# A change to a kernel

A Trainium2 kernel in raw Bass. Each change is traced through the code before it is run; then its result is given, and at the end why.

## The inputs

From the reference program:

~~~python
D_MODEL = 1024
BATCH = 1
SEQ = 256
DEPTH = 1
CONV_WIDTH = 512
CONV_KERNEL = 3
N_HEADS = 8
HEAD_DIM = 64
ATTN_WIDTH = N_HEADS * HEAD_DIM
MOBA_BLOCK = 256
MOBA_TOPK = 3
QUERY_CHUNK = 32
N_GROUPS = 4
EXPERTS_PER_GROUP = 8
N_EXPERTS = N_GROUPS * EXPERTS_PER_GROUP
EXPERT_TOPK = 2
D_EXPERT = 256
LN_EPS = 1e-5
IN_COLS = 3 * CONV_WIDTH + 3 * ATTN_WIDTH + 2 * D_MODEL
SPLITS = [CONV_WIDTH, 2 * CONV_WIDTH, 3 * CONV_WIDTH,
          3 * CONV_WIDTH + ATTN_WIDTH, 3 * CONV_WIDTH + 2 * ATTN_WIDTH,
          3 * CONV_WIDTH + 3 * ATTN_WIDTH, 3 * CONV_WIDTH + 3 * ATTN_WIDTH + D_MODEL]
kernel_name = 'hybrid_conv_moba_hmoe'
_drawn_inputs = setup_inputs
def setup_inputs(seed: int = 0) -> dict:
    key = jax.random.key(seed)
    ks = jax.random.split(key, 16)
    beta = (8.0 * DEPTH) ** -0.25
    nrm = lambda k, shape, sc: jax.random.normal(k, shape, jnp.float32) * sc
    ones = lambda n: jnp.ones((n,), jnp.float32)
    col_scale = jnp.concatenate([
        ones(CONV_WIDTH), ones(CONV_WIDTH), beta * ones(CONV_WIDTH),
        ones(ATTN_WIDTH), ones(ATTN_WIDTH), beta * ones(ATTN_WIDTH), ones(2 * D_MODEL)])
    return {
        'x': nrm(ks[0], (BATCH, SEQ, D_MODEL), 1.0),
        'w_in': nrm(ks[1], (DEPTH, D_MODEL, IN_COLS), D_MODEL ** -0.5) * col_scale,
        'conv_w': nrm(ks[2], (DEPTH, CONV_KERNEL, CONV_WIDTH), CONV_KERNEL ** -0.5),
        'w_out_conv': nrm(ks[3], (DEPTH, CONV_WIDTH, D_MODEL), beta * CONV_WIDTH ** -0.5),
        'w_out_attn': nrm(ks[4], (DEPTH, ATTN_WIDTH, D_MODEL), beta * ATTN_WIDTH ** -0.5),
        'w_o': nrm(ks[5], (DEPTH, D_MODEL, D_MODEL), beta * D_MODEL ** -0.5),
        'ln1_g': 1.0 + nrm(ks[6], (DEPTH, D_MODEL), 0.02),
        'ln1_b': nrm(ks[7], (DEPTH, D_MODEL), 0.02),
        'w_router_group': nrm(ks[8], (DEPTH, D_MODEL, N_GROUPS), D_MODEL ** -0.5),
        'w_router_expert': nrm(ks[9], (DEPTH, D_MODEL, N_EXPERTS), D_MODEL ** -0.5),
        'w_gate': nrm(ks[10], (DEPTH, N_EXPERTS, D_MODEL, D_EXPERT), beta * D_MODEL ** -0.5),
        'w_up': nrm(ks[11], (DEPTH, N_EXPERTS, D_MODEL, D_EXPERT), beta * D_MODEL ** -0.5),
        'w_down': nrm(ks[12], (DEPTH, N_EXPERTS, D_EXPERT, D_MODEL), beta * D_EXPERT ** -0.5),
        'ln2_g': 1.0 + nrm(ks[13], (DEPTH, D_MODEL), 0.02),
        'ln2_b': nrm(ks[14], (DEPTH, D_MODEL), 0.02),
    }
def setup_inputs(seed=0):
    import zlib
    import numpy as np
    out = dict(_drawn_inputs(seed))
    spreads = {}
    factors = {'ln1_b': 2.755, 'ln2_g': 7.51, 'ln2_b': 7.873, 'ln1_g': 2.675}
    for name, (base, spread) in spreads.items():
        noise = np.random.default_rng([zlib.crc32(name.encode()), seed]).standard_normal(out[name].shape)
        drawn = base * np.exp(spread * noise) if base else spread * noise
        out[name] = __import__('jax').numpy.asarray(drawn.astype(out[name].dtype))
    for name, factor in factors.items():
        out[name] = (out[name] * factor).astype(out[name].dtype)
    return out
~~~

## The kernel

This version passes the check below. Parts that the changes do not touch are left out, as marked.

~~~python
import numpy as np
import concourse.bass as bass
from concourse import mybir
from contextlib import ExitStack
F32 = mybir.dt.float32
F32R = mybir.dt.float32r
BF16 = mybir.dt.bfloat16
I32 = mybir.dt.int32
ALU = mybir.AluOpType
ACT = mybir.ActivationFunctionType
AX = mybir.AxisListType
P = 128
SEQ, DM = 256, 1024
TT = SEQ // P
KC = DM // P
CW, AW = 512, 512
CC = CW // P
NH, HD = 8, 64
NG, EPG, DE = 4, 8, 256
NE = NG * EPG
FC = DE // P
QE = 4
NQ = NE // QE
SLOTS = P // QE
NL = NG + NE
EPS = 1e-5
ALPHA = 2.0 ** 0.25
SCALE = HD ** -0.5
MASKED = -1e30
MAX_ROUNDS = NQ + TT * SEQ // SLOTS
N_CONSTS = 12
N_SMALL = 16 * 7
FAR = 1e6
COL_B, COL_C, COL_X, COL_Q, COL_K, COL_V = (CW * i for i in range(6))
COL_GA = 3 * CW + 3 * AW
COL_GB = COL_GA + DM
GRP = 2 * P
NRAW, NSPL = 2, 4
HALF = 512
X1_PARTS = TT
WARM_X, WARM_UNIT, WARM_NORM = 8, 8, 4
WARM_ROUND = 4, 3
def hybrid_block(nc, x, w_in, conv_w, w_out_conv, w_out_attn, w_o, ln1_g, ln1_b,
                 w_router_group, w_router_expert, w_gate, w_up, w_down, ln2_g, ln2_b, out):
    x_v = x[0, :, :].rearrange("(t p) d -> p t d", p=P)
    out_v = out[0, :, :].rearrange("(t p) d -> p t d", p=P)
    win_v = w_in[0, :, :].rearrange("(p k) c -> p k c", k=KC)
    wc_v = w_out_conv[0, :, :].rearrange("(j p) d -> p j d", p=P)
    wa_v = w_out_attn[0, :, :].rearrange("(j p) d -> p j d", p=P)
    wo_v = w_o[0, :, :].rearrange("(j p) d -> p j d", p=P)
    convw_v = conv_w[0, :, :].rearrange("i (j p) -> p j i", p=P)
    gcol_v = ln1_g[0, :].rearrange("(p k) -> p k", k=KC)
# ... lines 53 to 55 left out
    wg_v = w_gate[0, :, :, :].rearrange("e (p k) f -> p e k f", k=KC)
    wu_v = w_up[0, :, :, :].rearrange("e (p k) f -> p e k f", k=KC)
    wd_v = w_down[0, :, :, :].rearrange("e (p j) d -> p e j d", j=FC)
    ctx = ExitStack()
    with ctx:
        def sb(name, shape, dt=F32, where=ctx):
            return where.enter_context(nc.sbuf_tensor(name, shape, dt))
        def sem(name):
            return ctx.enter_context(nc.semaphore(name))
# ... lines 65 to 80 left out
        before = sb("before", [P, P], BF16)
# ... lines 82 to 95 left out
        moments = sb("moments", [P, TT, 2])
        rstd = sb("rstd", [P, TT])
        shift = sb("shift", [P, 1])
# ... lines 99 to 101 left out
        bounds = sb("bounds", [P, 16], I32)
# ... lines 103 to 123 left out
        dn = sb("dn", [P, QE, FC, DM])
# ... lines 125 to 157 left out
        xg = sb("xg", [P, KC, P], where=xg_scope)
        xg_scope.close()
        ys = sb("ys", [P, DM])
# ... lines 161 to 166 left out
        put = sb("put", [P, SEQ])
        sg = sb("sg", [P, DE])
        hs = sb("hs", [P, DE])
        hT = sb("hT", [P, FC, P])
# ... lines 171 to 174 left out
        bank = [ctx.enter_context(nc.psum_tensor(f"bank{i}", [P, HALF], F32)) for i in range(8)]
        gu = [gu0, gu1]
        dn_early = [dn_z, dn_o, dn_x]
        NE_EARLY = len(dn_early)
# ... lines 179 to 181 left out
        small_in = sem("small_in")
        raw_in = [sem(f"raw_in{i}") for i in range(NRAW)]
        ln_in = sem("ln_in")
        gu_in = [sem(f"gu_in{i}") for i in range(2)]
        dn_in = sem("dn_in")
        dn_early_in = sem("dn_early_in")
        ln_row_done = sem("ln_row_done")
        ln2_in = sem("ln2_in")
        ln2_done = sem("ln2_done")
        dn_cols_in = [sem(f"dn_cols_in{i}") for i in range(2)]
        out_done = sem("out_done")
        ident_done = sem("ident_done")
        consts = sem("consts")
        pool_link = sem("pool_link")
        xT_ps = sem("xT_ps")
        xh_done = sem("xh_done")
        xl_done = sem("xl_done")
        hi_done = sem("hi_done")
        lo_done = sem("lo_done")
# ... lines 201 to 223 left out
        shift_done = sem("shift_done")
# ... lines 225 to 236 left out
        routed = sem("routed")
        rank_ps = sem("rank_ps")
        rank_read = sem("rank_read")
        rounds_done = sem("rounds_done")
        y_link = sem("y_link")
        last_normed = sem("last_normed")
        last_done = sem("last_done")
        round_link = sem("round_link")
        bank_free = {b: sem(f"bank_free{b}") for b in (4, 5, 6, 7)}
        pick_done = sem("pick_done")
        xg_ps = sem("xg_ps")
        xg_a = sem("xg_a")
        xg_v = sem("xg_v")
        put_ps = sem("put_ps")
        put_done = sem("put_done")
        gate_ps = sem("gate_ps")
        gu_ps = sem("gu_ps")
        pickw_done = sem("pickw_done")
        sg_done = sem("sg_done")
        hT_ps = sem("hT_ps")
        y_ps = sem("y_ps")
        added = sem("added")
        phase_a = ([("q", 0), ("q", 1), ("k", 0), ("k", 1), ("v", 0), ("v", 1)]
                   + [(n, c) for c in range(CC // 2) for n in ("cc", "cx", "cb")])
        lead = [("ga", 0), ("gb", 0)]
        NA = len(phase_a)
        PB = NA + len(lead)
        JP = KC // 2
        START = {"q": COL_Q, "k": COL_K, "v": COL_V, "cc": COL_C, "cx": COL_X, "cb": COL_B,
# ... lines 266 to 269 left out
        UNITS = 2 * len(sequence)
        U0 = 2 * PB
        UPJ = 8
        UA = 12
        assert U0 % NSPL == 0 and PB % NRAW == 0 and UPJ % NSPL == 0
        def unit(n):
            return sequence[n // 2][0], 2 * sequence[n // 2][1] + n % 2
        def evacuated(n):
            mine = ("q", "k", "v", "cc")
            on_act = unit(n)[0] in mine
            return on_act, sum((unit(m)[0] in mine) == on_act for m in range(n + 1))
        block = ctx.enter_context(nc.Block())
        @block.sync
        def _(sp):
            def load_pair(slot, kind, idx):
# ... lines 285 to 294 left out
                else:
                    for i in range(2):
                        sp.dma_start(dst[:, :, i * P:(i + 1) * P],
                                     wo_v[:, bass.ds(idx * 2 + i, 1), :].rearrange(
                                         "p a (k c) -> p (a k) c", k=KC)).then_inc(s, 16)
            def load_gu(h, q, experts=range(QE), parts=range(2)):
                for c in parts:
                    for e in experts:
                        sp.dma_start(gu[h][:, e, c, :, :],
                                     (wg_v, wu_v)[c][:, bass.ds(q * QE + e, 1), :, :]).then_inc(gu_in[h], 16)
            def load_dn_one(q, e):
                sp.dma_start(dn[:, bass.ds(e, 1), :, :],
                             wd_v[:, bass.ds(q * QE + e, 1), :, :]).then_inc(dn_in, 16)
            def load_dn(q):
                for e in range(QE):
                    load_dn_one(q, e)
            def load_dn_cols(h, q):
                for e in range(QE):
                    sp.dma_start(dn[:, e, :, h * HALF:(h + 1) * HALF],
                                 wd_v[:, q * QE + e, :, h * HALF:(h + 1) * HALF]
                                 ).then_inc(dn_cols_in[h], 16)
            for t in range(TT):
                sp.dma_start(x1[:, t, :], x_v[:, t, :]).then_inc(x_in, 16)
            ahead = [(e, c) for e in range(QE) for c in range(2)]
            for n in range(PB):
                if n >= NRAW:
                    sp.wait_ge(lo_done, 2 * (n - NRAW + 1))
                load_pair(n % NRAW, *sequence[n])
                if n == 1:
                    for dst, src in ((wr[:, :, 0:NG], wrg_v), (wr[:, :, NG:NL], wre_v),
                                     (gcol[:, :], gcol_v), (bcol[:, :], bcol_v),
                                     (convw[:, :, 0], convw_v[:, :, 0]), (convw[:, :, 1], convw_v[:, :, 1]),
                                     (convw[:, :, 2], convw_v[:, :, 2])):
                        sp.dma_start(dst, src, allow_slow_non_contiguous=True).then_inc(small_in, 16)
                if n >= NRAW and n % 3 != 1 and ahead:
                    e, c = ahead.pop(0)
                    sp.dma_start(gu0[:, e, c, :, :], (wg_v, wu_v)[c][:, e, :, :]).then_inc(gu_in[0], 16)
            assert not ahead
            with sp.Fori(0, JP - 1) as j:
# ... lines 334 to 344 left out
            def load_dn_early(i):
                sp.dma_start(dn_early[i][:, :, :], wd_v[:, QE + i, :, :]).then_inc(dn_early_in, 16)
            sp.wait_ge(unit_done, UNITS - 6)
            load_gu(1, 1, [0])
# ... lines 349 to 353 left out
            sp.wait_ge(acc_done, 2 * TT)
            load_gu(1, 1, [2, 3], parts=[1])
            sp.wait_ge(logit_ps, 1)
            load_dn_early(1)
            sp.wait_ge(x1p_done, TT)
            load_dn_early(2)
            sp.wait_ge(rounds_done, 1)
            def through(q):
                return sp.value_load(bounds[0:1, bass.ds(q, 1)], min_val=1, max_val=MAX_ROUNDS)
            over = through(1)
            sp.wait_ge(gate_ps, over)
            load_gu(0, 2, parts=[0])
            sp.wait_ge(y_ps, 2 * over)
            for e in range(NE_EARLY, QE):
                load_dn_one(1, e)
            load_gu(0, 2, parts=[1])
            sp.wait_ge(y_ps, 2 * through(2))
            for i, v in enumerate((ln1_g, ln1_b)):
                sp.dma_start(ln_row[0:1, i, :], v[0:1, :]).then_inc(ln_in, 16)
            load_dn(2)
            def load_quad(h, q):
                sp.wait_ge(gu_ps, through(q - 1))
                load_gu(h, q)
                sp.wait_ge(y_ps, 2 * through(q))
                load_dn(q)
            for q in range(3, NQ - 1):
                load_quad(q % 2, q)
            sp.wait_ge(gu_ps, through(NQ - 2))
            load_gu((NQ - 1) % 2, NQ - 1)
            sp.wait_ge(y_ps, 2 * through(NQ - 1))
            for h in range(2):
                load_dn_cols(h, NQ - 1)
            for t in range(TT):
                for h in range(2):
                    cols = slice(h * HALF, (h + 1) * HALF)
                    if (t, h) == (TT - 1, 1):
                        sp.wait_ge(last_done, 1)
                    else:
                        sp.wait_ge(x1_done, X1_PARTS + 2 * t + h + 1)
                    sp.dma_start(out_v[:, t, cols], result[:, t, cols]).then_inc(out_done, 16)
            sp.wait_ge(out_done, 16 * 2 * TT)
        @block.gpsimd
        def _(pool):
            linked = [0]
            def link(ins):
                linked[0] += 1
                ins.then_inc(pool_link, 1)
                pool.wait_ge(pool_link, linked[0])
            def const(ins):
                ins.then_inc(consts, 1)
# ... lines 404 to 448 left out
            pool.wait_ge(ln2_in, 32)
            for i, v in enumerate((lng, lnb)):
                pool.partition_broadcast(v[:, :], ln_row[0:1, i, :]).then_inc(ln2_done, 1)
            for t in range(TT):
                pool.wait_ge(moment_done, TT + t + 1)
                pool.tensor_tensor(rstd[:, t:t + 1], moments[:, t, 1:2], half_neg[:, 0:1],
                                   ALU.pow).then_inc(rstd_done, 1)
            pool.wait_ge(rstd_done, 2 * TT)
            t = TT - 1
            link(pool.tensor_tensor(shift[:, 0:1], moments[:, t, 0:1], rstd[:, t:t + 1], ALU.mult))
            pool.tensor_scalar(shift[:, 0:1], shift[:, 0:1], -1.0, None,
                               ALU.mult).then_inc(shift_done, 1)
            cols = slice(HALF, DM)
            pool.wait_ge(ln2_done, 2)
            pool.wait_ge(last_normed, 1)
            link(pool.tensor_tensor(result[:, 1, cols], result[:, 1, cols], lng[:, cols], ALU.mult))
            pool.tensor_tensor(result[:, 1, cols], result[:, 1, cols], lnb[:, cols],
                               ALU.add).then_inc(last_done, 1)
        @block.scalar
        def _(act):
            def high(n, j=None):
                pair, s, more = n // 2, n % NSPL, 0 if j is None else j
                if n % 2 == 0:
                    act.wait_ge(raw_in[pair % NRAW], more * 16 * UPJ // NRAW + 32 * (pair // NRAW + 1))
                if n >= NSPL:
                    by_pair = n % 2 == 0 and unit(n - NSPL)[0] == "v"
                    act.wait_ge(unit_done, more * UPJ + n - NSPL + 1 + by_pair)
                act.activation(wh[:, s, :].rearrange("p (k c) -> p k c", k=KC),
                               raw[:, pair % NRAW, :].rearrange("p (k c) -> p k c", k=KC)
                               [:, :, n % 2 * P:(n % 2 + 1) * P], ACT.Copy).then_inc(hi_done, 1)
            def attention(i):
                c = i // 3
                if i % 3 == 0 and 1 <= c <= CC:
                    for j in range(2):
# ... lines 483 to 485 left out
                        act.activation(pT[:, j, :, :],
                                       bank[2 + j][:, 0:3 * P].rearrange("p (b q) -> p b q", b=3),
                                       ACT.Copy).then_inc(pT_done, 1)
                if i % 3 == 0 and c < CC:
                    for j in range(2):
# ... lines 491 to 496 left out
                if i % 3 == 2 and 1 <= c <= CC:
                    act.wait_ge(pv_ps, c)
                    act.activation(oh[:, c - 1, :], bank[6 + (c - 1) % 2][:, 0:SEQ],
                                   ACT.Copy).then_inc(oh_done, 1)
            for b in range(KC // 2):
                act.wait_ge(xT_ps, b + 1)
                act.activation(xh[:, 2 * b:2 * b + 2, :],
                               bank[b][:, :].rearrange("p (k s) -> p k s", k=2),
                               ACT.Copy).then_inc(xh_done, 1)
            for n in range(NSPL):
                high(n)
            for n in range(U0):
# ... lines 509 to 514 left out
                if kind == "q":
                    act.activation(qT[:, c, :], src, ACT.Copy, scale=SCALE).then_inc(evac_a, 1)
                elif kind == "k":
                    act.activation(kT[:, c, :], src, ACT.Copy).then_inc(evac_a, 1)
                elif kind == "v":
                    act.activation(vv[:, n % 2, c // 2 * GRP:(c // 2 + 1) * GRP], src,
                                   ACT.Copy).then_inc(evac_a, 1)
                elif kind == "cc":
                    if c >= 2:
                        act.wait_ge(evac_v, evacuated(n - 4)[1])
                    act.activation(cc_t[:, c % 2, :], src, ACT.Copy).then_inc(evac_a, 1)
                high(n + NSPL)
                if kind == "cb":
                    act.wait_ge(z_done, c + 1)
                    act.activation(zh[:, c, :], z_t[:, :], ACT.Copy).then_inc(zh_done, 1)
            def gates():
                for m in range(2):
                    act.activation(sig[:, m, :], bank[4 + m][:, :], ACT.Sigmoid).then_inc(sig_done, 1)
            def y_high(j, m):
                act.wait_ge(y_done, 2 * j + m + 1)
                act.activation(yh[:, m, :], yt[:, m, :], ACT.Copy).then_inc(yh_done, 1)
            act.wait_ge(unit_done, U0)
            gates()
# ... lines 538 to 547 left out
            for t in range(TT):
                for h in range(2):
                    act.wait_ge(acc_done, 2 * t + h + 1)
                    act.activation(x1[:, t, h * HALF:(h + 1) * HALF], bank[2 * t + h][:, :],
                                   ACT.Copy).then_inc(z_sb[t], 1)
            for b in (4, 5, 6):
                t, g = (b - 4) // 2, b % 2
                act.wait_ge(x1T_ps, b - 3)
                act.activation(x1T[:, g * KC // 2:(g + 1) * KC // 2, t * P:(t + 1) * P],
                               bank[b][:, :].rearrange("p (k s) -> p k s", s=P),
                               ACT.Copy).then_inc(bank_free[b], 1)
            act.wait_ge(neg_mean_done, 1)
            for t in range(TT):
                act.wait_ge(z_sb[t], 2)
                act.activation(x1p[:, t, :, :], x1[:, t, :].rearrange("q (p k) -> q k p", k=KC), ACT.Identity,
                               scale=rstd[:, t:t + 1], bias=neg_mean[:, t:t + 1]).then_inc(x1p_done, 1)
            def take_gathered(n):
                act.wait_ge(xg_ps, 2 * n - 1)
                for k in range(KC // 2):
                    ins = act.activation(xg[:, k, :], bank[4][:, k * P:(k + 1) * P], ACT.Identity,
                                         scale=gcol[:, k:k + 1], bias=bcol[:, k:k + 1])
                ins.then_inc(xg_a, 1)
            def compute(n):
                act.wait_ge(gu_ps, n)
                act.activation(sg[:, :], bank[6][:, 0:DE], ACT.Sigmoid).then_inc(sg_done, 1)
                act.wait_ge(put_ps, n)
                act.activation(put[:, :], bank[7][:, SEQ:2 * SEQ], ACT.Copy).then_inc(put_done, 1)
                act.wait_ge(hT_ps, n)
                act.activation(hT[:, :, :], bank[7][:, 0:SEQ].rearrange("p (j s) -> p j s", j=FC),
                               ACT.Copy).then_inc(bank_free[7], 1)
                act.wait_ge(y_ps, 2 * n - 1)
                act.activation(ys[:, 0:HALF], bank[4][:, :], ACT.Copy).then_inc(bank_free[4], 1)
            act.wait_ge(gexp_in, 1)
            act.activation(e_out, e_in, ACT.Exp).then_inc(gexp_done, 1)
            take_gathered(1)
            act.wait_ge(rounds_done, 1)
            last = act.value_load(bounds[0:1, NQ + 1:NQ + 2], min_val=NQ - 1, max_val=MAX_ROUNDS)
            act.wait_ge(pickw_done, TT)
            with act.Fori(0, last) as c:
                compute(c + 1)
                take_gathered(c + 2)
            compute(last + 1)
            act.wait_ge(shift_done, 1)
            act.activation(result[:, 1, HALF:DM], bank[3][:, :], ACT.Identity, scale=rstd[:, 1:2],
                           bias=shift[:, 0:1]).then_inc(last_normed, 1)
        @block.vector
        def _(dve):
            linked = [0]
            def link(ins):
                linked[0] += 1
                ins.then_inc(dve_link, 1)
                dve.wait_ge(dve_link, linked[0])
            def low(n, j=None):
                pair, s, more = n // 2, n % NSPL, 0 if j is None else j
                dve.wait_ge(hi_done, more * UPJ + n + 1)
                dve.tensor_tensor(wl[:, s, :].rearrange("p (k c) -> p k c", k=KC),
                                  raw[:, pair % NRAW, :].rearrange("p (k c) -> p k c", k=KC)
                                  [:, :, n % 2 * P:(n % 2 + 1) * P],
                                  wh[:, s, :].bitcast(F32).rearrange("p (k c) -> p k c", k=KC),
                                  ALU.subtract).then_inc(lo_done, 1)
            def attention(i):
                c = i // 3
                if i % 3 == 0 and c < CC:
# ... lines 611 to 618 left out
                    for j in range(2):
                        dve.wait_ge(score_sb, 2 * c + j + 1)
                        dve.tensor_reduce(nmax[:, j, 0:1], sc[:, j, 0, :], AX.X, ALU.max, negate=True)
                        dve.tensor_reduce(nmax[:, j, 1:2], sc[:, j, 1:3, :], AX.XY, ALU.max,
                                          negate=True).then_inc(nmax_done, 1)
                if i % 3 == 1 and c < CC:
                    dve.wait_ge(exp_done, 2 * c + 2)
# ... lines 626 to 677 left out
            def y_chunk(j, m):
                dve.wait_ge(unit_done, UPJ * j + U0 + m + 1)
                dve.wait_ge(sig_done, 2 * j + m + 1)
                dve.tensor_tensor(sig[:, m, :], sig[:, m, :], bank[6 + m][:, :],
                                  ALU.mult).then_inc(y_link, 1)
                dve.wait_ge(y_link, 2 * j + m + 1)
                dve.tensor_tensor(yt[:, m, :], sig[:, m, 0:SEQ], sig[:, m, SEQ:2 * SEQ],
                                  ALU.add).then_inc(y_done, 1)
            def y_low(j, m):
                dve.wait_ge(yh_done, 2 * j + m + 1)
                dve.tensor_tensor(yl[:, m, :], yt[:, m, :], yh[:, m, :].bitcast(F32),
                                  ALU.subtract).then_inc(yl_done, 1)
# ... lines 690 to 700 left out
            def variance(t):
                link(dve.bn_aggr(moments[:, t, :], stats[:, t, :, :]))
                dve.tensor_scalar(moments[:, t, 1:2], moments[:, t, 1:2], EPS, None,
                                  ALU.add).then_inc(moment_done, 1)
# ... lines 705 to 713 left out
            dve.tensor_copy(x1T[:, KC // 2:KC, P:2 * P],
                            bank[7][:, :].rearrange("p (k s) -> p k s", s=P)).then_inc(bank_free[7], 1)
            dve.wait_ge(rstd_done, 2)
            dve.scalar_tensor_tensor(neg_mean[:, :], moments[:, :, 0], -1.0, rstd[:, :],
# ... lines 718 to 723 left out
            link(ins)
            def over(v, n):
                return v.unsqueeze(2).to_broadcast([P, TT, n])
            def first_max(v, key, n, top, eq, hot, scratch, op=ALU.is_equal):
                link(dve.tensor_reduce(top, v, AX.X, ALU.max))
                for t in range(TT):
                    ins = dve.scalar_tensor_tensor(eq[:, t, :], v[:, t, :], top[:, t:t + 1], key,
                                                   ALU.is_ge, ALU.mult)
                link(ins)
                link(dve.tensor_reduce(scratch, eq, AX.X, ALU.max))
                link(dve.tensor_tensor(hot, eq, over(scratch, n), op))
# ... lines 735 to 761 left out
            rf, ri = rounds_f[0:1, :, :], rounds_i[0:1, 0, 0:NQ]
            dve.tensor_reduce(rf[:, 0, NQ:2 * NQ], counts, AX.X, ALU.max).then_inc(rank_read, 1)
            link(dve.tensor_scalar(rank[:, :, :], rank[:, :, :], -FAR, None, ALU.add))
            def pick_slots(quad):
                for t in range(TT):
                    dve.tensor_tensor(pick[:, t, :, :],
                                      slot_id[:, :].unsqueeze(1).to_broadcast([P, QE, SLOTS]),
                                      rank[:, t, bass.ds(quad * QE, QE)].unsqueeze(2).to_broadcast(
                                          [P, QE, SLOTS]), ALU.is_equal).then_inc(pick_done, 1)
            pick_slots(0)
            link(dve.tensor_scalar(ri, rf[:, 0, NQ:2 * NQ], float(SLOTS - 1), None, ALU.add))
# ... lines 773 to 783 left out
            dve.tensor_scalar(bounds[0:1, NQ + 1:NQ + 2], rf[:, 3, 2 * NQ - 1:2 * NQ], -1.0, None, ALU.add)
            dve.tensor_copy(bounds[0:1, 0:NQ + 1], rf[:, 3, NQ - 1:2 * NQ]).then_inc(rounds_done, 1)
            def take_gathered(n):
                dve.wait_ge(xg_ps, 2 * n)
                for k in range(KC // 2, KC):
                    ins = dve.tensor_scalar(xg[:, k, :], bank[5][:, k % 4 * P:(k % 4 + 1) * P],
                                            gcol[:, k:k + 1], bcol[:, k:k + 1], ALU.mult, ALU.add)
                ins.then_inc(xg_v, 1)
# ... lines 792 to 799 left out
            link(dve.tensor_tensor(comb[:, :, :], comb[:, :, :], part, ALU.add))
            def weigh_slots(n, quad):
                dve.wait_ge(pick_done, 2 * n)
                for t in range(TT):
                    dve.tensor_tensor(pickw[:, t, :, :], pick[:, t, :, :],
                                      comb[:, t, bass.ds(quad * QE, QE)].unsqueeze(2).to_broadcast(
                                          [P, QE, SLOTS]), ALU.mult).then_inc(pickw_done, 1)
                dve.tensor_scalar(rank[:, :, bass.ds(quad * QE, QE)], rank[:, :, bass.ds(quad * QE, QE)],
                                  float(-SLOTS), None, ALU.add).then_inc(round_link, 1)
            def compute(c, coming):
                dve.wait_ge(round_link, 2 * c + 1)
                dve.wait_ge(pickw_done, 2 * c + 2)
                pick_slots(coming)
                dve.wait_ge(sg_done, c + 1)
                dve.tensor_tensor(hs[:, :], sg[:, :], bank[6][:, 0:DE],
                                  ALU.mult).then_inc(round_link, 1)
                dve.wait_ge(round_link, 2 * c + 2)
                dve.tensor_tensor(hs[:, :], hs[:, :], bank[6][:, DE:2 * DE],
                                  ALU.mult).then_inc(bank_free[6], 1)
                dve.wait_ge(y_ps, 2 * c + 2)
                dve.tensor_copy(ys[:, HALF:DM], bank[5][:, :]).then_inc(bank_free[5], 1)
            weigh_slots(1, 0)
            dve.wait_ge(rounds_done, 1)
            total = dve.value_load(bounds[0:1, NQ:NQ + 1], min_val=NQ, max_val=MAX_ROUNDS)
            last = dve.value_load(bounds[0:1, NQ + 1:NQ + 2], min_val=NQ - 1, max_val=MAX_ROUNDS)
            with dve.Fori(0, last) as c:
                coming = dve.value_load(quad_of[0:1, bass.ds(c + 1, 1)], min_val=0, max_val=NQ - 1)
                compute(c, coming)
                take_gathered(c + 2)
                weigh_slots(c + 2, coming)
            compute(last, NQ - 1)
            dve.wait_ge(added, 4 * total + 2)
            for t in range(TT):
                dve.bn_stats(stats[:, t, 0, :], bank[2 * t][:, :])
            for t in range(TT):
                dve.wait_ge(added, 4 * total + 3 + t)
                link(dve.bn_stats(stats[:, t, 1, :], bank[2 * t + 1][:, :]))
                variance(t)
            dve.wait_ge(ln2_done, 2)
            for t in range(TT):
                halves = [(h, slice(h * HALF, (h + 1) * HALF)) for h in range(2 - t)]
                for h, cols in halves:
                    ins = dve.scalar_tensor_tensor(result[:, t, cols], bank[2 * t + h][:, :], moments[:, t, 0:1],
                                                   lng[:, cols], ALU.subtract, ALU.mult)
                link(ins)
                dve.wait_ge(rstd_done, TT + t + 1)
                for h, cols in halves:
                    dve.scalar_tensor_tensor(result[:, t, cols], result[:, t, cols], rstd[:, t:t + 1],
                                             lnb[:, cols], ALU.mult, ALU.add).then_inc(x1_done, 1)
        @block.tensor
        def _(pe):
            def low_words(n):
                s = n % NSPL
                return (wh[:, s, :].rearrange("p (k c) -> p k c", k=KC),
                        wl[:, s, :].rearrange("p (k c) -> p k c", k=KC))
            def product(dst, n, ks, high_in, low_in):
                h, l = low_words(n)
                for i, k in enumerate(ks):
                    if n == 0 and k % 2 == 0:
                        pe.wait_ge(xl_done, k // 2 + 1)
                    for w, v in ((h, high_in), (h, low_in), (l, high_in)):
                        mm = pe.matmul(dst, w[:, k, :], v[:, i, :], start=(i == 0 and w is h and v is high_in),
                                       stop=(i == len(ks) - 1 and w is l))
                return mm
            def seed(over_zeros):
                for t in range(TT):
                    for h in range(2):
                        mm = pe.matmul(bank[2 * t + h][:, :], alpha_i[:, :],
                                       (x1n if over_zeros else x1)[:, t, h * HALF:(h + 1) * HALF],
                                       start=not over_zeros, stop=True, skip_group_check=True)
                        if over_zeros:
                            mm.then_inc(added, 1)
            def attention(i):
                c = i // 3
# ... lines 874 to 882 left out
                if i % 3 == 0 and c < CC:
# ... lines 884 to 888 left out
                    for j in range(2):
                        hp = slice(HD * j, HD * (j + 1))
                        pe.matmul(bank[j][:, P:3 * P], qT[hp, c, P:SEQ], kT[hp, c, :],
                                  start=True, stop=True).then_inc(score_ps, 1)
                if i % 3 == 2 and 1 <= c <= CC:
                    d = c - 1
# ... lines 895 to 904 left out
                    mm.then_inc(pv_ps, 1)
            def stay_warm(n, b=7):
                for _ in range(n):
                    pe.matmul(bank[b][:, 0:P], ident[:, :], ident[:, :], start=True, stop=True)
# ... lines 909 to 918 left out
            for n in range(U0):
# ... lines 920 to 930 left out
                if n < 2 * NA:
                    if n >= 2:
                        on_act, count = evacuated(n - 2)
                        pe.wait_ge(evac_a if on_act else evac_v, count)
                    dst = bank[4 + n % 2][:, 0:SEQ]
                else:
                    on_act, count = evacuated(2 * NA - 1 - (n == 2 * NA))
                    if c < 2 and kind == "ga":
                        pe.wait_ge(evac_a if on_act else evac_v, count)
                    half = 0 if kind == "ga" else 1
                    dst = bank[4 + n % 2][:, half * SEQ:(half + 1) * SEQ]
# ... lines 942 to 954 left out
            def branches(j, m):
                pe.wait_ge(lo_done, UPJ * j + U0 + m + 1)
                product(bank[6 + m][:, 0:SEQ], U0 + m, range(CC), zh, zl)
                product(bank[6 + m][:, SEQ:2 * SEQ], U0 + m, range(CC, KC), oh, ol).then_inc(unit_done, 1)
            def merge(j, m, at, final=False):
                n = U0 + at + m
                pe.wait_ge(lo_done, UPJ * j + n + 1)
# ... lines 962 to 996 left out
            def transpose_tile(t):
                pe.wait_ge(z_sb[t], 2)
                for k in range(KC):
                    mm = pe.transpose(bank[4 + 2 * t + k // 4][:, (k % 4) * P:(k % 4 + 1) * P],
                                      x1[:, t, k::KC], ident[:, :])
                    if k % 4 == 3:
                        mm.then_inc(x1T_ps, 1)
            def logits(t, g):
                pe.wait_ge(bank_free[4 + 2 * t + g], 1)
                for k in range(g * KC // 2, (g + 1) * KC // 2):
                    mm = pe.matmul(bank[4][:, t * NL:(t + 1) * NL], x1T[:, k, t * P:(t + 1) * P],
                                   wr[:, k, 0:NL], start=(k == 0), stop=(k == KC - 1), skip_group_check=True)
                return mm
# ... lines 1010 to 1027 left out
            pe.matmul(bank[5][:, TT * NE:(TT + 1) * NE], ones_b[:, :], second,
                      start=False, stop=True).then_inc(rank_ps, 1)
            def gather(c):
                pe.wait_ge(pick_done, 2 * c + 2)
                for k in range(KC):
                    for t in range(TT):
                        mm = pe.matmul(bank[4 + k // 4][:, (k % 4) * P:(k % 4 + 1) * P], x1p[:, t, k, :],
                                       pick[:, t, :, :].rearrange("p e s -> p (e s)"),
                                       start=(t == 0), stop=(t == TT - 1))
                    if k % 4 == 3:
                        mm.then_inc(xg_ps, 1)
            pe.wait_ge(rank_read, 1)
            pe.wait_ge(x1p_done, TT)
            gather(0)
            pe.wait_ge(rounds_done, 1)
            def dn_loaded(q):
                pe.wait_ge(dn_in, 16 * (QE * (q + 1) - (NE_EARLY if q >= 1 else 0)))
                if q == 1:
                    pe.wait_ge(dn_early_in, 16 * NE_EARLY)
            def dn_of(q, e):
                return dn_early[e] if q == 1 and e < NE_EARLY else dn[:, e, :, :]
            def quad(q, first, half, loads, in_columns):
                    w = gu[half]
                    end = pe.value_load(bounds[0:1, q + 1:q + 2], min_val=1, max_val=MAX_ROUNDS)
                    with pe.Fori(first, end) as c:
                        pe.wait_ge(xg_a, c + 1)
                        pe.wait_ge(bank_free[6], c + 1)
                        pe.wait_ge(gu_in[half], 2 * QE * 16 * loads)
                        passes = [slice(0, 1), slice(1, 2)] if q == 0 else [slice(0, 2)]
                        for part in passes:
                            for k in range(KC):
                                if k == KC // 2:
                                    pe.wait_ge(xg_v, c + 1)
                                for e in range(QE):
                                    g = slice(SLOTS * e, SLOTS * (e + 1))
                                    mm = pe.matmul(bank[6][g, part.start * DE:part.stop * DE], xg[:, k, g],
                                                   w[:, e, part, k, :],
                                                   start=(k == 0), stop=(k == KC - 1), skip_group_check=True)
                            mm.then_inc(gu_ps if part.stop == 2 else gate_ps, 1)
                        pe.wait_ge(bank_free[7], c + 1)
                        pe.wait_ge(pickw_done, 2 * c + 2)
                        for t in range(TT):
                            mm = pe.transpose(bank[7][:, SEQ + t * P:SEQ + (t + 1) * P],
                                              pickw[:, t, :, :].rearrange("p e s -> p (e s)"), ident[:, :])
                        mm.then_inc(put_ps, 1)
                        stay_warm(WARM_ROUND[0], 5)
                        pe.wait_ge(bank_free[6], c + 2)
                        pe.wait_ge(put_done, c + 1)
                        for j in range(FC):
                            mm = pe.transpose(bank[7][:, j * P:(j + 1) * P], hs[:, j::FC],
                                              ident[:, :])
                        mm.then_inc(hT_ps, 1)
                        stay_warm(WARM_ROUND[1], 5)
                        pe.wait_ge(bank_free[7], c + 2)
                        for h in range(2):
                            if in_columns:
                                pe.wait_ge(dn_cols_in[h], QE * 16)
                            elif h == 0:
                                dn_loaded(q)
                            for j in range(FC):
                                for e in range(QE):
                                    g = slice(SLOTS * e, SLOTS * (e + 1))
                                    mm = pe.matmul(bank[4 + h][g, :], hT[:, j, g],
                                                   dn_of(q, e)[:, j, h * HALF:(h + 1) * HALF],
                                                   start=(j == 0), stop=(j == FC - 1))
                            mm.then_inc(y_ps, 1)
                        for h in range(2):
                            pe.wait_ge(bank_free[4 + h], c + 2)
                            for t in range(TT):
                                pe.matmul(bank[2 * t + h][:, :], put[:, t * P:(t + 1) * P],
                                          ys[:, h * HALF:(h + 1) * HALF], start=False, stop=True,
                                          skip_group_check=True).then_inc(added, 1)
                        gather(c + 1)
                    return end
            begin = 0
            for q in range(NQ):
                begin = quad(q, begin, q % 2, q // 2 + 1, q == NQ - 1)
                if q == 4:
                    pe.wait_ge(x1_done, X1_PARTS)
                    seed(True)
_INS = ['x', 'w_in', 'conv_w', 'w_out_conv', 'w_out_attn', 'w_o', 'ln1_g', 'ln1_b',
        'w_router_group', 'w_router_expert', 'w_gate', 'w_up', 'w_down', 'ln2_g', 'ln2_b']
def kernel(**inputs):
# ... lines 1111 to 1116 left out
    for name in _INS:
        a = _np.ascontiguousarray(inputs[name])
        arrays[f"in_{name}"] = a
        args.append(nc.dram_tensor(f"in_{name}", a.shape, _mybir.dt.from_np(a.dtype),
                                   kind="ExternalInput").ap())
    args.append(nc.dram_tensor("out_0", (1, SEQ, DM), _mybir.dt.float32, kind="ExternalOutput").ap())
# ... lines 1123 to 1126 left out
~~~

## The check

Each version is built for the chip and then run in the instruction-level simulator with its race detector on. The run must end, and the outputs must be finite and agree with the reference within bounds. A version can fail by a data race, a semaphore race, a deadlock, NaN or inf, wrong values, a read of memory that it has not written, or a refusal by the build. The simulator fills memory that was never written with NaN and refuses most reads of bytes that still belong to an earlier tile. The race detector takes semaphore waits and drains, with what follows from them, as order. Queue order serves between TensorE's matmuls and transposes, except in the row-tile case below; on another engine it does not order a compute instruction's write after an earlier compute instruction's read, whatever the distance. It also counts as data races, when nothing orders them, two engines on one PSUM bank and 32-partition quadrant, reads included; two matmuls from different row tiles of one tiling mode into one bank and quadrant; and two Pool instructions in which different Q7 cores both read or both write the same 16 partitions, the cores being counted from each operand's start partition. A wait on an engine's compute instruction covers its earlier compute instructions. Most reads of SBUF or PSUM bytes last written under another tensor's name are refused, padding included.

## Change 1, to the kernel above

~~~diff
--- before.py
+++ after.py
@@ -38,8 +38,11 @@
 NRAW, NSPL = 2, 4
 HALF = 512
 X1_PARTS = TT
+Y_PIECES = ((4, 0, HALF), (5, HALF, HALF + HALF // 2), (6, HALF + HALF // 2, DM))
+NY = len(Y_PIECES)
 WARM_X, WARM_UNIT, WARM_NORM = 8, 8, 4
 WARM_ROUND = 4, 3
+WARM_LAST = 12
 def hybrid_block(nc, x, w_in, conv_w, w_out_conv, w_out_attn, w_o, ln1_g, ln1_b,
                  w_router_group, w_router_expert, w_gate, w_up, w_down, ln2_g, ln2_b, out):
     x_v = x[0, :, :].rearrange("(t p) d -> p t d", p=P)
@@ -188,7 +191,8 @@
         ln_row_done = sem("ln_row_done")
         ln2_in = sem("ln2_in")
         ln2_done = sem("ln2_done")
-        dn_cols_in = [sem(f"dn_cols_in{i}") for i in range(2)]
+        dn_cols_in = [sem(f"dn_cols_in{i}") for i in range(NY)]
+        last_gu_in = [[sem(f"last_gu_in{c}{e}") for e in range(QE)] for c in range(2)]
         out_done = sem("out_done")
         ident_done = sem("ident_done")
         consts = sem("consts")
@@ -243,6 +247,7 @@
         last_done = sem("last_done")
         round_link = sem("round_link")
         bank_free = {b: sem(f"bank_free{b}") for b in (4, 5, 6, 7)}
+        y_taken = [sem(f"y_taken{i}") for i in range(NY)]
         pick_done = sem("pick_done")
         xg_ps = sem("xg_ps")
         xg_a = sem("xg_a")
@@ -308,11 +313,14 @@
             def load_dn(q):
                 for e in range(QE):
                     load_dn_one(q, e)
-            def load_dn_cols(h, q):
+            def load_dn_cols(i, q):
+                _, lo, hi = Y_PIECES[i]
                 for e in range(QE):
-                    sp.dma_start(dn[:, e, :, h * HALF:(h + 1) * HALF],
-                                 wd_v[:, q * QE + e, :, h * HALF:(h + 1) * HALF]
-                                 ).then_inc(dn_cols_in[h], 16)
+                    sp.dma_start(dn[:, e, :, lo:hi], wd_v[:, q * QE + e, :, lo:hi]).then_inc(dn_cols_in[i], 16)
+            def load_last_gu(c):
+                for e in range(QE):
+                    sp.dma_start(gu[(NQ - 1) % 2][:, e, c, :, :],
+                                 (wg_v, wu_v)[c][:, (NQ - 1) * QE + e, :, :]).then_inc(last_gu_in[c][e], 16)
             for t in range(TT):
                 sp.dma_start(x1[:, t, :], x_v[:, t, :]).then_inc(x_in, 16)
             ahead = [(e, c) for e in range(QE) for c in range(2)]
@@ -363,26 +371,27 @@
             over = through(1)
             sp.wait_ge(gate_ps, over)
             load_gu(0, 2, parts=[0])
-            sp.wait_ge(y_ps, 2 * over)
+            sp.wait_ge(y_ps, NY * over)
             for e in range(NE_EARLY, QE):
                 load_dn_one(1, e)
             load_gu(0, 2, parts=[1])
-            sp.wait_ge(y_ps, 2 * through(2))
+            sp.wait_ge(y_ps, NY * through(2))
             for i, v in enumerate((ln1_g, ln1_b)):
                 sp.dma_start(ln_row[0:1, i, :], v[0:1, :]).then_inc(ln_in, 16)
             load_dn(2)
             def load_quad(h, q):
                 sp.wait_ge(gu_ps, through(q - 1))
                 load_gu(h, q)
-                sp.wait_ge(y_ps, 2 * through(q))
+                sp.wait_ge(y_ps, NY * through(q))
                 load_dn(q)
             for q in range(3, NQ - 1):
                 load_quad(q % 2, q)
             sp.wait_ge(gu_ps, through(NQ - 2))
-            load_gu((NQ - 1) % 2, NQ - 1)
-            sp.wait_ge(y_ps, 2 * through(NQ - 1))
-            for h in range(2):
-                load_dn_cols(h, NQ - 1)
+            for c in range(2):
+                load_last_gu(c)
+            sp.wait_ge(y_ps, NY * through(NQ - 1))
+            for i in range(NY):
+                load_dn_cols(i, NQ - 1)
             for t in range(TT):
                 for h in range(2):
                     cols = slice(h * HALF, (h + 1) * HALF)
@@ -455,9 +464,8 @@
                                    ALU.pow).then_inc(rstd_done, 1)
             pool.wait_ge(rstd_done, 2 * TT)
             t = TT - 1
-            link(pool.tensor_tensor(shift[:, 0:1], moments[:, t, 0:1], rstd[:, t:t + 1], ALU.mult))
-            pool.tensor_scalar(shift[:, 0:1], shift[:, 0:1], -1.0, None,
-                               ALU.mult).then_inc(shift_done, 1)
+            pool.tensor_scalar(shift[:, 0:1], moments[:, t, 0:1], rstd[:, t:t + 1], -1.0,
+                               ALU.mult, ALU.mult).then_inc(shift_done, 1)
             cols = slice(HALF, DM)
             pool.wait_ge(ln2_done, 2)
             pool.wait_ge(last_normed, 1)
@@ -568,15 +576,17 @@
                                          scale=gcol[:, k:k + 1], bias=bcol[:, k:k + 1])
                 ins.then_inc(xg_a, 1)
             def compute(n):
-                act.wait_ge(gu_ps, n)
+                act.wait_ge(gate_ps, n)
                 act.activation(sg[:, :], bank[6][:, 0:DE], ACT.Sigmoid).then_inc(sg_done, 1)
                 act.wait_ge(put_ps, n)
                 act.activation(put[:, :], bank[7][:, SEQ:2 * SEQ], ACT.Copy).then_inc(put_done, 1)
                 act.wait_ge(hT_ps, n)
                 act.activation(hT[:, :, :], bank[7][:, 0:SEQ].rearrange("p (j s) -> p j s", j=FC),
                                ACT.Copy).then_inc(bank_free[7], 1)
-                act.wait_ge(y_ps, 2 * n - 1)
-                act.activation(ys[:, 0:HALF], bank[4][:, :], ACT.Copy).then_inc(bank_free[4], 1)
+                for i in (0, 2):
+                    b, lo, hi = Y_PIECES[i]
+                    act.wait_ge(y_ps, NY * n - (NY - 1) + i)
+                    act.activation(ys[:, lo:hi], bank[b][:, 0:hi - lo], ACT.Copy).then_inc(y_taken[i], 1)
             act.wait_ge(gexp_in, 1)
             act.activation(e_out, e_in, ACT.Exp).then_inc(gexp_done, 1)
             take_gathered(1)
@@ -814,13 +824,14 @@
                 dve.tensor_tensor(hs[:, :], sg[:, :], bank[6][:, 0:DE],
                                   ALU.mult).then_inc(round_link, 1)
                 dve.wait_ge(round_link, 2 * c + 2)
-                dve.tensor_tensor(hs[:, :], hs[:, :], bank[6][:, DE:2 * DE],
+                dve.wait_ge(gu_ps, c + 1)
+                dve.tensor_tensor(hs[:, :], hs[:, :], bank[5][:, 0:DE],
                                   ALU.mult).then_inc(bank_free[6], 1)
-                dve.wait_ge(y_ps, 2 * c + 2)
-                dve.tensor_copy(ys[:, HALF:DM], bank[5][:, :]).then_inc(bank_free[5], 1)
+                b, lo, hi = Y_PIECES[1]
+                dve.wait_ge(y_ps, NY * c + 2)
+                dve.tensor_copy(ys[:, lo:hi], bank[b][:, 0:hi - lo]).then_inc(y_taken[1], 1)
             weigh_slots(1, 0)
             dve.wait_ge(rounds_done, 1)
-            total = dve.value_load(bounds[0:1, NQ:NQ + 1], min_val=NQ, max_val=MAX_ROUNDS)
             last = dve.value_load(bounds[0:1, NQ + 1:NQ + 2], min_val=NQ - 1, max_val=MAX_ROUNDS)
             with dve.Fori(0, last) as c:
                 coming = dve.value_load(quad_of[0:1, bass.ds(c + 1, 1)], min_val=0, max_val=NQ - 1)
@@ -828,11 +839,12 @@
                 take_gathered(c + 2)
                 weigh_slots(c + 2, coming)
             compute(last, NQ - 1)
-            dve.wait_ge(added, 4 * total + 2)
-            for t in range(TT):
+            first = 2 * TT + TT * NY * last
+            for t in range(TT):
+                dve.wait_ge(added, first + t + 1)
                 dve.bn_stats(stats[:, t, 0, :], bank[2 * t][:, :])
             for t in range(TT):
-                dve.wait_ge(added, 4 * total + 3 + t)
+                dve.wait_ge(added, first + TT * (NY - 1) + t + 1)
                 link(dve.bn_stats(stats[:, t, 1, :], bank[2 * t + 1][:, :]))
                 variance(t)
             dve.wait_ge(ln2_done, 2)
@@ -1046,57 +1058,74 @@
                     pe.wait_ge(dn_early_in, 16 * NE_EARLY)
             def dn_of(q, e):
                 return dn_early[e] if q == 1 and e < NE_EARLY else dn[:, e, :, :]
-            def quad(q, first, half, loads, in_columns):
+            def quad(q, first, half, loads, last_quad):
                     w = gu[half]
                     end = pe.value_load(bounds[0:1, q + 1:q + 2], min_val=1, max_val=MAX_ROUNDS)
                     with pe.Fori(first, end) as c:
                         pe.wait_ge(xg_a, c + 1)
                         pe.wait_ge(bank_free[6], c + 1)
-                        pe.wait_ge(gu_in[half], 2 * QE * 16 * loads)
-                        passes = [slice(0, 1), slice(1, 2)] if q == 0 else [slice(0, 2)]
-                        for part in passes:
+                        if not last_quad:
+                            pe.wait_ge(gu_in[half], 2 * QE * 16 * loads)
+                        for part in range(2):
+                            if last_quad:
+                                pe.wait_ge(bank_free[7], c + 1)
+                                for e in range(QE):
+                                    pe.wait_ge(last_gu_in[part][e], 16)
+                                    if e < QE - 1:
+                                        stay_warm(WARM_LAST)
                             for k in range(KC):
                                 if k == KC // 2:
                                     pe.wait_ge(xg_v, c + 1)
                                 for e in range(QE):
                                     g = slice(SLOTS * e, SLOTS * (e + 1))
-                                    mm = pe.matmul(bank[6][g, part.start * DE:part.stop * DE], xg[:, k, g],
+                                    mm = pe.matmul(bank[6 - part][g, 0:DE], xg[:, k, g],
                                                    w[:, e, part, k, :],
                                                    start=(k == 0), stop=(k == KC - 1), skip_group_check=True)
-                            mm.then_inc(gu_ps if part.stop == 2 else gate_ps, 1)
+                            mm.then_inc(gu_ps if part else gate_ps, 1)
                         pe.wait_ge(bank_free[7], c + 1)
                         pe.wait_ge(pickw_done, 2 * c + 2)
                         for t in range(TT):
                             mm = pe.transpose(bank[7][:, SEQ + t * P:SEQ + (t + 1) * P],
                                               pickw[:, t, :, :].rearrange("p e s -> p (e s)"), ident[:, :])
                         mm.then_inc(put_ps, 1)
-                        stay_warm(WARM_ROUND[0], 5)
+                        stay_warm(WARM_ROUND[0], 4)
                         pe.wait_ge(bank_free[6], c + 2)
                         pe.wait_ge(put_done, c + 1)
                         for j in range(FC):
                             mm = pe.transpose(bank[7][:, j * P:(j + 1) * P], hs[:, j::FC],
                                               ident[:, :])
                         mm.then_inc(hT_ps, 1)
-                        stay_warm(WARM_ROUND[1], 5)
+                        stay_warm(WARM_ROUND[1], 4)
                         pe.wait_ge(bank_free[7], c + 2)
-                        for h in range(2):
-                            if in_columns:
-                                pe.wait_ge(dn_cols_in[h], QE * 16)
-                            elif h == 0:
+                        def down(i):
+                            b, lo, hi = Y_PIECES[i]
+                            if last_quad:
+                                pe.wait_ge(dn_cols_in[i], QE * 16)
+                            elif i == 0:
                                 dn_loaded(q)
                             for j in range(FC):
                                 for e in range(QE):
                                     g = slice(SLOTS * e, SLOTS * (e + 1))
-                                    mm = pe.matmul(bank[4 + h][g, :], hT[:, j, g],
-                                                   dn_of(q, e)[:, j, h * HALF:(h + 1) * HALF],
+                                    mm = pe.matmul(bank[b][g, 0:hi - lo], hT[:, j, g], dn_of(q, e)[:, j, lo:hi],
                                                    start=(j == 0), stop=(j == FC - 1))
                             mm.then_inc(y_ps, 1)
-                        for h in range(2):
-                            pe.wait_ge(bank_free[4 + h], c + 2)
+                        def scatter(i):
+                            _, lo, hi = Y_PIECES[i]
+                            pe.wait_ge(y_taken[i], c + 1)
                             for t in range(TT):
-                                pe.matmul(bank[2 * t + h][:, :], put[:, t * P:(t + 1) * P],
-                                          ys[:, h * HALF:(h + 1) * HALF], start=False, stop=True,
+                                pe.matmul(bank[2 * t + lo // HALF][:, lo % HALF:lo % HALF + hi - lo],
+                                          put[:, t * P:(t + 1) * P], ys[:, lo:hi], start=False, stop=True,
                                           skip_group_check=True).then_inc(added, 1)
+                        down(0)
+                        down(1)
+                        if last_quad:
+                            scatter(0)
+                            down(2)
+                        else:
+                            down(2)
+                            scatter(0)
+                        scatter(1)
+                        scatter(2)
                         gather(c + 1)
                     return end
             begin = 0
~~~

### Trace

1. The diff, hunk by hunk.
- Constants: `Y_PIECES` = (bank 4, cols 0:512), (bank 5, 512:768), (bank 6, 768:1024); `NY`=3; `WARM_LAST`=12.
- Semaphores: three `dn_cols_in`, eight `last_gu_in`, three `y_taken`.
- SP: `load_dn_cols` goes by piece, `load_last_gu` is added, and `y_ps` waits are scaled by 3.
- Pool: `shift` is made by one `tensor_scalar`.
- ACT `compute`: sigmoid waits `gate_ps`; pieces 0 and 2 are copied to `ys`.
- DVE `compute`: the up product is read from bank 5, piece 1 is copied, and `total` goes.
- DVE tail: `added` thresholds.
- PE `quad`: up product to bank 5, warm-up matmuls on banks 4 and 7, and `down`/`scatter` over three pieces.

2. SP reuse of `gu` and `dn`. `bounds[q]` counts the rounds of quads below q. `gate_ps` now rises once per round in every quad, formerly only in quad 0. `sp.wait_ge(gate_ps, over)` with `over = through(1)` still means that quad 0's last gate pass is complete, so `gu0` part 0 may be refilled. `y_ps` rises three times per round, in `down(0)`, `down(1)`, `down(2)`; `NY * through(q)` is met by the third increment of the last round before quad q. That covers every `dn` read there. `load_last_gu` writes `gu[1]` after `gu_ps >= through(6)`; its last reader is quad 5, whose rounds are all counted. Closed.

3. DMA counts for the last quad. `gu_in[1]` now gets only loads 1 to 3 (quads 1, 3, 5; 128 each), and quad 7 skips that wait. Each `last_gu_in[part][e]` gets one DMA of 16 and is waited for 16, before part's matmuls read `w[:, e, part, k, :]`. The eight boxes fill 4 experts × 2 parts. `dn_cols_in[i]` gets 4×16 and is waited for 64 on all four experts. Column ranges 0:512, 512:768 and 768:1024 tile DM. A second trip in quad 7 meets satisfied waits. No gap.

4. Could the up product in bank 5 collide with the gathered data? `gather(c)` puts k=4..7 in bank 5, which DVE reads in `take_gathered` before `xg_v`. In part 0, at k=4, PE does `pe.wait_ge(xg_v, c + 1)`; part 1 follows in PE order. So bank 5 is read out before the first up matmul. Both parts write 256 columns with `start=(k == 0)` in each 32-partition quadrant, and gate and up are in separate banks, so neither clears the other's bits.

5. Readers of gate and up. ACT waits `gate_ps >= n` and reads bank 6 while PE writes bank 5: different banks. DVE waits `sg_done`, reads bank 6, then `round_link` 2c+2 for `hs`, then `gu_ps >= c+1`, and reads bank 5, one PSUM input only. Its increment takes `bank_free[6]` to c+2. PE waits for c+2 before the `hT` transposes, hence before `down(1)` writes bank 5 and `down(2)` writes bank 6. The ACT sigmoid read precedes through `sg_done`. Closed.

6. Warm-up targets. `stay_warm(..., 4)` writes bank 4 cols 0:128. ACT's last reader is `take_gathered`, covered by `xg_a >= c+1` at the round's start, and piece 0 of the prior round was covered by `y_taken[0]` before `gather`. In quad 7, bank 7 is written with default `b=7` after `bank_free[7] >= c+1`. The count is 1 from DVE's x1T copy plus one per `hT` read, so at c=7 the value 8 means round 6's `hT` read is done; the `put` read came earlier on ACT and is covered. Later transposes overwrite the columns used. Nothing reads the warm-up result.

7. Pieces over one round, c=0 (n=1). `y_ps` goes 1, 2, 3. ACT waits 3·1−2+0=1 for bank 4 and 3 for bank 6; DVE waits 2 for bank 5. At c=5: 16, 17, 18, with ACT at 16 and 18 and DVE at 17. At the last quad the order is `down(0)`, `down(1)`, `scatter(0)`, `down(2)`; `scatter(0)` needs `y_taken[0]`, from ACT at 3c+1, already given. ACT then waits for 3c+3, from `down(2)`. No cycle.

8. Next-round reuse. Is piece 2 in bank 6 safe from the next gate pass? `bank_free[6] >= c+2` was reached before piece 2 was written, so that wait alone does not cover ACT's read. However, `scatter(2)` waits `y_taken[2] >= c+1`, and it precedes `gather(c + 1)` and the next round on PE. Banks 4 and 5 are likewise covered by `y_taken[0]` and `[1]` before `gather`. Each `y_taken` has one engine incrementing it. Rewriting `ys` follows `y_ps` of the next round, behind the earlier scatter matmuls, which by the Trainium skill's TensorE page complete in program order.

9. Scatter addresses: piece 0 goes to bank 2t cols 0:512; piece 1 (lo=512) to bank 2t+1 cols 0:256; piece 2 (lo=768) to cols 256:512. Rows of `ys` match in width. `start=False` adds exactly once per column per round, as before.

10. Tail counts. `seed(True)` adds 4, each round 6. Before the last round `added` = 4+6·last, which is `first`. The last round's scatter(0) makes first+1 (bank 0) and first+2 (bank 2): the waits are `first + t + 1`. Scatter(1) makes +3, +4; scatter(2) makes +5 (bank 1), +6 (bank 3): the waits are first+4+t+1. While DVE reads bank 0, PE may write bank 2, 1 or 3, never 0. `total` has no other printed use.

11. Buffers across the earlier sigmoid. Does ACT rewrite `sg` too early with `gate_ps`? The next gate pass waits `bank_free[6] >= c+2`, after DVE's products, hence after the `sg` read. DVE rewrites `hs` only after `sg_done`, after the next `gate_ps`, behind PE's `hT` transposes. Held.

12. Pool. `tensor_scalar(shift, moments, rstd, -1.0, mult, mult)` takes a `[P, 1]` pointer and an fp32 immediate, all in SBUF. `rstd` is covered by `rstd_done >= 2·TT`, `moments` by `moment_done`. All start at partition 0. Value −mean·rstd is unchanged. `link` counts itself, so removal of one call shifts nothing.

13. Removed `bank_free[4]`/`[5]` increments: the printed waits on them are `logits` only, for 1, given by the x1T copies. Twelve net new semaphores sit below the 256 on the core, of which some are reserved, by the names printed; the whole sum has unprinted members.

14. Weighing: the riskiest access is ACT's read of piece 2 in bank 6 against the next gate pass, closed by `pe.wait_ge(y_taken[i], c + 1)` in `scatter(2)`. No fault is found on the printed lines; the forecast is a pass.

Verdict before the run: it passes the check (chance of passing: 88 in 100).

### Result

The version passed the check. It also gave the right result on a Trainium2 chip.

## Why change 1 passed

A near version failed with a data race:

~~~text
PsumBankConflict: PSUM bank conflict (core 0): Activation READ(bank6) and the earlier PE WRITE(bank6) both use PSUM bank 6, partitions 0-31, and nothing orders them: the earlier instruction is PE instruction #1446 and engine Activation is only synchronized with PE instructions through #1437.
Prior Instruction I-2697 :  PE Matmult out=[dt.float32@bank6_set+256:[[512, 32], [1, 256]]] in=[dt.float32@gu0_set+2560:[[16384, 128], [1, 256]], dt.float32@xg_set+256:[[1024, 128], [1, 32]]] start_tensor_calc=False stop_tensor_calc=False tile_size=(128, 32) tile_position=(0, 0) 
[cut]
~~~

From that version to this one:

~~~diff
--- before.py
+++ after.py
@@ -826,5 +826,5 @@
                 dve.wait_ge(round_link, 2 * c + 2)
                 dve.wait_ge(gu_ps, c + 1)
-                dve.tensor_tensor(hs[:, :], hs[:, :], bank[6][:, DE:2 * DE],
+                dve.tensor_tensor(hs[:, :], hs[:, :], bank[5][:, 0:DE],
                                   ALU.mult).then_inc(bank_free[6], 1)
                 b, lo, hi = Y_PIECES[1]
@@ -1079,5 +1079,5 @@
                                 for e in range(QE):
                                     g = slice(SLOTS * e, SLOTS * (e + 1))
-                                    mm = pe.matmul(bank[6][g, part * DE:(part + 1) * DE], xg[:, k, g],
+                                    mm = pe.matmul(bank[6 - part][g, 0:DE], xg[:, k, g],
                                                    w[:, e, part, k, :],
                                                    start=(k == 0), stop=(k == KC - 1), skip_group_check=True)
@@ -1089,5 +1089,5 @@
                                               pickw[:, t, :, :].rearrange("p e s -> p (e s)"), ident[:, :])
                         mm.then_inc(put_ps, 1)
-                        stay_warm(WARM_ROUND[0], 5)
+                        stay_warm(WARM_ROUND[0], 4)
                         pe.wait_ge(bank_free[6], c + 2)
                         pe.wait_ge(put_done, c + 1)
@@ -1096,5 +1096,5 @@
                                               ident[:, :])
                         mm.then_inc(hT_ps, 1)
-                        stay_warm(WARM_ROUND[1], 5)
+                        stay_warm(WARM_ROUND[1], 4)
                         pe.wait_ge(bank_free[7], c + 2)
                         def down(i):
~~~

The place that could most easily break is ACT's sigmoid. After the change it starts on `act.wait_ge(gate_ps, n)`, while PE goes straight on with the up pass. What keeps this right is `mm = pe.matmul(bank[6 - part][g, 0:DE], xg[:, k, g],`: gate goes to bank 6 and up to bank 5, so ACT reads one bank while PE writes another.

The near version wrote both parts into bank 6. Its message shows a PE write at `bank6_set+256`, which is the start of the up columns (`part * DE` with part 1), against an Activation read of bank 6 on partitions 0-31. Activation was synchronized with PE only through #1437, and the write is #1446. The columns are disjoint, but the checker counts bank and quadrant; the Trainium skill's PSUM page also says disjoint columns of one bank and quadrant collide on the chip.

Moving up to bank 5 needs three companions, all in the code. DVE reads `bank[5][:, 0:DE]` after `dve.wait_ge(gu_ps, c + 1)`. The warm-up matmuls move from bank 5 to bank 4, since DVE may still be reading bank 5 at the first of them, which comes before `pe.wait_ge(bank_free[6], c + 2)`. And `pe.wait_ge(xg_v, c + 1)` in part 0 comes before the first up matmul, so the gathered half has left bank 5.

The trace in hindsight. The forecast was right. Step 5 decided it ("PE writes bank 5: different banks"), with step 4 for bank 5's earlier contents and step 6 for the warm-up's move to bank 4.

The count in step 13, "Twelve net new semaphores", is right: `dn_cols_in` grows from 2 to 3, `last_gu_in` adds 8 and `y_taken` adds 3.

Step 14 names piece 2 in bank 6 as the riskiest access; it is closed as stated, but the near version broke at the sigmoid read of step 5 instead. The result settles step 13's doubt about unprinted semaphores: the build accepted the total. Step 10's "no other printed use" of `total` is also borne out.

To carry over. When a reader's wait is moved to an earlier increment so that it overlaps the producer's next pass, check that the next pass writes another PSUM bank, since disjoint columns of one bank and quadrant still conflict. Then check who still reads or writes the bank it moved to.
